# A change to a kernel

A Trainium2 kernel in raw Bass. Each change is traced through the code before it is run; then its result is given, and at the end why.

## The inputs

From the reference program:

~~~python
D_MODEL = 1024
BATCH = 1
SEQ = 256
DEPTH = 1
CONV_DIM = 1024
CONV_WIDTH = 3
DIFF_HEADS = 8
DIFF_HEAD_DIM = 64
DIFF_V_DIM = 2 * DIFF_HEAD_DIM
Q_BLOCK = 128
N_BUCKETS = 32
MAX_DISTANCE = 128
MEM_LEN = 256
CROSS_HEADS = 4
CROSS_HEAD_DIM = D_MODEL // CROSS_HEADS
PEER_HEADS = 8
N_KEYS = 128
N_EXPERTS = N_KEYS * N_KEYS
PEER_TOPK = 16
PEER_DK = 256
PEER_DK_HALF = PEER_DK // 2
PEER_CHUNK = 128
IN_SPLITS = [CONV_DIM, CONV_DIM, CONV_DIM,
             DIFF_HEADS * 2 * DIFF_HEAD_DIM,
             DIFF_HEADS * 2 * DIFF_HEAD_DIM,
             DIFF_HEADS * DIFF_V_DIM,
             D_MODEL, D_MODEL]
IN_COLS = sum(IN_SPLITS)
DEPTH_2 = 2
N_A = DEPTH_2 // 2
N_B = DEPTH_2 - N_A
HEAD_DIM = 64
MIX_WIDTH = D_MODEL
MEM_HEADS = 4
MEM_WIDTH = MEM_HEADS * HEAD_DIM
MAIN_WIDTH = MIX_WIDTH - MEM_WIDTH
POOL_WINDOWS = (2, 4, 8, 16)
POOL_GROUPS = len(POOL_WINDOWS)
POOL_GROUP_DIM = MAIN_WIDTH // POOL_GROUPS
SWA_Q_HEADS = MAIN_WIDTH // HEAD_DIM
WINDOW = 128
def setup_inputs(seed=0):
    out = dict(first_inputs(seed))
    for name, value in second_inputs(seed + 1).items():
        if name != "x":
            out[name + "_2"] = value
    return out
def setup_inputs(seed=0):
    import zlib
    import numpy as np
    out = dict(_drawn_inputs(seed))
    spreads = {}
    factors = {'lambda_q1': 5.273,
     'lambda_k2': 8.0,
     'subln_g': 6.29,
     'norm_cross_g': 8.0,
     'norm_mem_g': 8.0,
     'norm_ffn_g': 8.0,
     'w_pq': 3.941,
     'sub_keys': 3.964,
     'peer_u': 4.354,
     'peer_v': 3.938,
     'norm_mix_2': 4.254,
     'pool_scale_2': 4.228,
     'kv_norm_2': 8.0,
     'k_norm_2': 8.0,
     'q_norm_2': 23.104,
     'mem_norm_2': 8.0,
     'mem_q_norm_2': 8.0,
     'mem_k_norm_2': 8.0,
     'sinks_2': 64.0,
     'norm_mlp_2': 5.459}
    for name, (base, spread) in spreads.items():
        noise = np.random.default_rng([zlib.crc32(name.encode()), seed]).standard_normal(out[name].shape)
        drawn = base * np.exp(spread * noise) if base else spread * noise
        out[name] = __import__('jax').numpy.asarray(drawn.astype(out[name].dtype))
    for name, factor in factors.items():
        out[name] = (out[name] * factor).astype(out[name].dtype)
    return out
~~~

## The kernel

This version passes the check below. Parts that the changes do not touch are left out, as marked.

~~~python
import math
from contextlib import ExitStack
import numpy as np
import concourse.bass as bass
from concourse import mybir
F32 = mybir.dt.float32
F32R = mybir.dt.float32r
I32 = mybir.dt.int32
U32 = mybir.dt.uint32
ALU = mybir.AluOpType
ACT = mybir.ActivationFunctionType
AX = mybir.AxisListType
P = 128
D = 1024
S = 256
KC = D // P
TB = S // P
CW = 512
HEADS = 8
HD = 64
# ... lines 21 to 26 left out
PAIRS = PH * TOPK
# ... lines 28 to 30 left out
POOL_WINDOWS = (2, 4, 8, 16)
# ... lines 32 to 53 left out
CHUNKS = (["q", "q", "k", "k", "v", "v", "cx", "cx", "cc", "cc", "cb", "cb", "gc", "gc", "ga", "ga"]
          + ["ck", "ck", "cv", "cv", "cout", "cout", "aout", "aout", "mixo", "mixo"]
          + ["cq", "cq", "co", "co", "pq", "pq", "pq", "pq"]
          + ["mkva", "mkvb", "ina", "ina", "outa", "outa"] + ["upa"] * 8 + ["downa"] * 8
          + ["kvb", "inb", "inb", "outb", "outb"] + ["upb"] * 8 + ["downb"] * 8)
NCHUNK = len(CHUNKS)
NHALF = 2 * NCHUNK
WIDE = ("v", "cv", "mixo", "co", "outa", "outb", "downa", "downb")
MEMORY = ("mkva", "mkvb")
PAIRED = ("q", "k", "cx", "ck", "cq", "upa", "upb")
# ... lines 64 to 69 stand in the diff
SPARE = 2 * CHUNKS.index("pq") % RAW
def ring():
    first, later = 2 * CHUNKS.index("pq"), 2 * CHUNKS.index("ina")
    slot, turn, before = [], [], []
# ... lines 74 to 86 left out
ROOT_LATER = ("cross", "ffn", "mlpa", "mixb", "mlpb")
ROOTED = [n for n in FIRST_CHUNK if n not in ROOT_LATER]
# ... lines 89 to 94 left out
def plan():
    lin, last, misc, early = {}, {}, {}, {}
    lin_uses, misc_uses = [0] * 4, [0] * 4
    def place(where, uses, key, bank=None):
        bank = len(where) % 4 if bank is None else bank
        where[key] = 4 * uses[bank] + bank
        uses[bank] += 1
# ... lines 102 to 136 left out
    def m(*name):
        place(misc, misc_uses, name, len(misc) % 2 if name[0] == "sc" else None)
# ... lines 139 to 145 left out
        for key in between:
# ... lines 147 to 173 left out
    for h in range(PH):
        m("sc", h)
    for l in "ab":
        for j in range(4):
# ... lines 178 to 184 stand in the diff
    norm("mlpa")
    norm("mixb")
    m("kr")
    for j in range(2):
# ... lines 189 to 192 left out
    return lin, last, misc, early
def build(nc, x_in, mem_in, mem2_in, wstream, experts, vecs_in, bc_in, final_g, rel_in, keys_in, pool_in,
          consts_in, onehot_in, cnt_in, scratch, out):
    LIN, LAST, MISC, EARLY = plan()
    ctx = ExitStack()
    with ctx:
# ... lines 199 to 201 left out
        def sem(name):
            sems[name] = ctx.enter_context(nc.semaphore(name))
            return sems[name]
# ... lines 205 to 210 left out
        op_hi, op_lo = op[:, 0], op[:, 1]
# ... lines 212 to 217 left out
        arena = sb("arena", [P, 21508])
        ident = consts[:, 0:P]
        mean128 = consts[:, P:2 * P]
        mean64 = consts[:, 2 * P:3 * P]
        iota16 = consts[:, 3 * P:3 * P + TOPK]
        def part(at, *shape):
            n = int(np.prod(shape))
            v = arena[:, at:at + n]
            if len(shape) == 2:
                v = v.rearrange("p (a b) -> p a b", a=shape[0])
            if len(shape) == 3:
                v = v.rearrange("p (a b c) -> p a b c", a=shape[0], b=shape[1])
            if len(shape) == 4:
                v = v.rearrange("p (a b c d) -> p a b c d", a=shape[0], b=shape[1], c=shape[2])
            return v
        prob = part(18432, 4, TB, S)
        prob_t = part(20480, 2, 2 * S)
        root_diag = part(18432, TB, P)
# ... lines 236 to 243 left out
        bias = part(14336, HEADS, S)
# ... lines 245 to 252 left out
        junk = part(16384, KC, S)
# ... lines 254 to 256 left out
        keys = raw[:, SPARE, :, :].rearrange("p a (b k) -> p (a b) k", b=2)
        rows = part(0, GSLOTS, 2 * D)
        score = part(16384, TB, 2 * PH, NKEYS)
        staged = [part(at, 2, S) for at in 2 * [19456, 19968] + 2 * [16384, 16896]]
# ... lines 261 to 266 stand in the diff
        raw2 = part(13568, KC, S)
        q_swa = part(0, 2, KC, S)
        k_swa = part(4096, 2, S)
        sqk = part(13568, 4, S)
# ... lines 271 to 273 left out
        query_root = part(17664, 4, 8)
# ... lines 275 to 278 left out
        gfin = part(16384, D)
        x_gained = part(17408, D)
# ... lines 281 to 312 left out
        small = sb("small", [P, 16])
# ... lines 314 to 319 left out
        norm_hi = sem("norm_hi")
        norm_lo = sem("norm_lo")
# ... lines 322 to 327 left out
        lin_free = [sem(f"lin_free{i}") for i in range(4)]
        misc_full = sem("misc_full")
        misc_free = [sem(f"misc_free{i}") for i in range(4)]
# ... lines 331 to 341 left out
        scores_ready = sem("scores_ready")
        gfin_in = sem("gfin_in")
        pool_in_s = sem("pool_in_s")
        alibi_in = sem("alibi_in")
# ... lines 346 to 351 stand in the diff
        v_zeros = sem("v_zeros")
        query_gains = sem("query_gains")
        out_s = sem("out_s")
        dve_chain = sem("dve_chain")
# ... lines 356 to 361 left out
        root_ready = sem("root_ready")
# ... lines 363 to 389 left out
        acc_used = sem("acc_used")
# ... lines 391 to 398 left out
        def lin_bank(key):
            return banks[LIN[key] % 4]
        def misc_bank(key):
            return banks[4 + MISC[key] % 4]
        def wait_lin(eng, key):
            if key in EARLY:
                eng.wait_ge(first_block_done, EARLY[key])
            else:
                eng.wait_ge(half_done, LAST[key])
        def wait_misc(eng, key):
            eng.wait_ge(misc_full, MISC_ORDER[key] + 1)
        def empty_lin(ins, key):
            ins.then_inc(lin_free[LIN[key] % 4], 1)
        def empty_misc(ins, key):
            ins.then_inc(misc_free[MISC[key] % 4], 1)
        def lin_emptied(eng, key):
            eng.wait_ge(lin_free[LIN[key] % 4], LIN[key] // 4 + 1)
        def misc_emptied(eng, key):
            eng.wait_ge(misc_free[MISC[key] % 4], MISC[key] // 4 + 1)
        def gain(name):
            a, n = VEC[name]
            return vecs[:, a:a + n]
        NORMS = ["mix", "mem", "mem2", "cross", "ffn", "final", "mixa", "mlpa", "mixb", "mlpb"]
        def stats(n):
            st = stat[:, NORMS.index(n) % 2, :]
            return st[:, 0:4].rearrange("p (t j) -> p t j", t=TB), st[:, 8:10], st[:, 10:12], st[:, 12:14]
# ... lines 425 to 431 left out
        def norm_pairs(n, k=0):
            return 4 * OPERANDS.index((n, k))
# ... lines 434 to 437 left out
        n_units = n_items = 0
        for kind, items, group in (("diff", HEADS, 2), ("cross", CROSS_HEADS, 1), ("mema", MEM_HEADS, 1),
                                   ("swa", SWA_HEADS, 1), ("memb", MEM_HEADS, 1)):
# ... lines 441 to 447 stand in the diff
            ins.then_inc(ready, 1)
        def point(eng, name):
            eng.wait_ge(ready, POINTS.index(name) + 1)
# ... lines 451 to 460 left out
        def _(sp):
            def load(n):
# ... lines 463 to 469 left out
                sp.dma_start(r, wstream[STREAM[n]].rearrange("p (a b) -> p a b", a=KC)).then_inc(landed, 16)
# ... lines 471 to 495 left out
        def _(pool):
            pool.memset(small[:, 14:16], -0.5).then_inc(pool_chain, 1)
            pool.wait_ge(pool_chain, 1)
            def rstd(n, tb=None):
# ... lines 500 to 503 left out
                pool.tensor_tensor(rs[:, c], ms[:, c], small[:, 14:16][:, c], ALU.pow).then_inc(rstd_s, 1)
# ... lines 505 to 528 left out
            for t in (3, 4):
# ... lines 530 to 532 left out
                for level in range(last + 1):
                    dst, src, back = sums[level + 1], sums[level], POOL_WINDOWS[level] // 2
                    pool.tensor_copy(dst[:, t, 0:back], src[:, t, 0:back])
                    step(pool.tensor_tensor(dst[:, t, back:S], src[:, t, back:S], src[:, t, 0:S - back], ALU.add))
                for lo, hi, group in window_parts(t):
                    ins = pool.tensor_tensor(w0[lo:hi, t, :], sums[group + 1][lo:hi, t, :], cnt[lo:hi, t, :], ALU.mult)
# ... lines 539 to 556 left out
        def _(act):
# ... lines 558 to 563 left out
            def high_parts(upto):
                for n in range(halves[0], min(upto, NHALF)):
                    act.wait_ge(raw_in[SLOT[n]], 16 * (TURN[n] + 1))
                    if n >= HI:
                        act.wait_ge(half_done, n - HI + 1)
                    act.activation(w_hi[:, n % HI, :, :], raw[:, SLOT[n], :, :], ACT.Copy).then_inc(hi_ready, 1)
                halves[0] = max(halves[0], upto)
            def product(key):
                high_parts(LAST[key] + 2)
                wait_lin(act, key)
# ... lines 574 to 580 left out
            def high_rows(n, gain_, buf, k=0, tiles=range(4)):
                for j in tiles:
# ... lines 583 to 585 left out
                    for f in range(2):
                        t = 2 * j + f
                        e = act.activation(op_hi[:, buf, t, :], misc_bank(("xT", n, j))[:, f * S:(f + 1) * S], ACT.Copy,
                                           scale=gain(gain_)[:, t:t + 1])
                    e.then_inc(norm_hi, 1)
            def squares_and_rows(n, weight, buf, gain_=None):
                def square(c, tb):
                    lin_emptied(act, (weight, 2 * c + tb))
                    act.activation(junk[:, 4 * tb + 2 * c:4 * tb + 2 * c + 2, :],
                                   x[:, tb, c * CW:(c + 1) * CW].rearrange("p (a b) -> p a b", a=2), ACT.Square,
                                   accum_out=stats(n)[0][:, tb, c:c + 1]).then_inc(squares, 1)
# ... lines 597 to 607 left out
            def exps(kind, u):
# ... lines 609 to 618 left out
                for qb in range(TB):
                    n = seen_keys(kind, qb)
                    scale = {}
                    if kind == "cross":
                        scale = dict(scale=roots_of("cross")[:, qb:qb + 1])
                    if kind in ("mema", "swa", "memb"):
                        scale = dict(scale=query_inv.rearrange("p a b -> p (a b)")[:, query_at(kind, u, qb)])
                    e = act.activation(prob[:, r, qb, 0:n], src[:, qb, 0:n], ACT.Exp, **scale,
                                       bias=nmax[:, r, qb:qb + 1], accum_out=ssum[:, r, qb:qb + 1])
# ... lines 628 to 644 left out
            def attention(kind, items, group, lag, fill=(), between=None, after=None, begun=False):
# ... lines 646 to 651 left out
                for i in range(items):
# ... lines 653 to 660 left out
                    elif after:
                        free_prob(kind, i + lag, group)
                        exps(after, i + lag - items)
                    if i < len(fill) and fill[i]:
# ... lines 665 to 675 stand in the diff
                e = act.activation(dst, src, ACT.Copy, scale=scale) if scale is not None \
                    else act.activation(dst, src, ACT.Copy)
                empty_lin(e, key)
            sum_squares("mix", x, lambda tb: act.wait_ge(x_in_s[tb], 16))
            high_parts(1)
            act.wait_ge(vecs_in_s, 16)
            high_rows("mix", "mix", 0)
            point(act, "zeros")
            for j in range(4):
# ... lines 685 to 688 left out
                chain(act, act.activation(q_half[0:HD, 0, 2 * j:2 * j + 2, :], src[0:HD], ACT.Copy,
                                          scale=HD ** -0.5), act_chain)
                act.activation(q_half[HD:P, 1, 2 * j:2 * j + 2, :], src[HD:P], ACT.Copy, scale=HD ** -0.5)\
                   .then_inc(queries_ready, 1)
            act.wait_ge(squares, squares_of("mix"))
# ... lines 694 to 722 left out
            act.activation(small[:, 2:4], small[:, 0:2], ACT.Exp).then_inc(lam_exps, 1)
# ... lines 724 to 733 left out
            def gate_sigmoid(name, dst):
                for j in range(4):
                    lin_emptied(act, (name, j))
                act.activation(dst[:, :, :], dst[:, :, :], ACT.Sigmoid).then_inc(gates_ready, 1)
# ... lines 738 to 743 left out
            act.activation(sub_mean, means, ACT.Identity, bias=small[0:HEADS, 8:9]).then_inc(sub_means, 1)
# ... lines 745 to 776 left out
            act.sem_inc(gelu_ready, 1)
# ... lines 778 to 797 left out
            def weigh_rows(k):
                s = k % GSLOTS
                act.wait_ge(dot_ready, k + 2)
                act.activation(gact[:, s:s + 2], dots[:, s:s + 2], ACT.Gelu,
                               scale=stats("ffn")[3][:, k // PAIRS:k // PAIRS + 1]).then_inc(gelu_ready, 1)
                act.wait_ge(gelu_ready, k // 2 + 2)
                act.wait_ge(row_free, k + 2)
                for e in range(2):
                    at = k % PAIRS + e
                    act.activation(wact[:, s + e:s + e + 1], gact[:, s + e:s + e + 1], ACT.Copy,
                                   scale=weight[:, k // PAIRS, at:at + 1]).then_inc(wact_ready, 1)
                act.wait_ge(wact_ready, k + 2)
                for e in range(2):
                    act.activation(diag[:, s + e, :], ident, ACT.Copy, scale=wact[:, s + e:s + e + 1])\
                       .then_inc(diag_ready, 1)
            def square_block(n, tb, src, dst):
                act.activation(dst, src, ACT.Square, accum_out=stats(n)[1][:, tb:tb + 1]).then_inc(squares, 1)
            def high_block(tb, j):
                for f in range(2):
# ... lines 817 to 823 stand in the diff
                wait_misc(act, key)
                if l == 1 and j == 0:
                    act.wait_ge(hf_ready, 2)
                for f in range(2):
                    t = 2 * j + f
                    e = act.activation(mem_hi[l][:, t, :], misc_bank(key)[:, f * S:(f + 1) * S], ACT.Copy,
                                       scale=gain("mem2" + "ab"[l])[:, t:t + 1])
                e.then_inc(norm_hi, 1)
# ... lines 832 to 839 left out
            def root_memory(l):
                key = ("mkr", "ab"[l])
                wait_misc(act, key)
                empty_misc(act.activation(mem_root[:, 2 * l:2 * l + 2, :],
                                          misc_bank(key).rearrange("p (a b) -> p a b", a=2), ACT.Sqrt,
                                          bias=small[:, 9:10]), key)
            def memory_work(k):
# ... lines 847 to 863 left out
                if k == 148:
                    act.wait_ge(norm_lo, norm_pairs("mem2", 1) + 4)
# ... lines 866 to 876 left out
            for n in range(TB * PH):
                for j in range(0, TOPK, 2):
# ... lines 879 to 882 left out
                    if n == TB * PH - 1 and j == 10:
                        act.wait_ge(early_turned, 1)
                        for i in range(4):
                            e = high_block(0, i)
                        e.then_inc(early_hi, 1)
                if n == PH - 1:
                    act.dma_start(gfin, bass.AP(final_g.tensor, 0, [[0, P], [1, D]])).then_inc(gfin_in, 16)
                if n == PH:
                    act.wait_ge(acc_used, 2)
                    square_block("final", 0, x[:, 0, :], x_gained)
# ... lines 893 to 908 stand in the diff
                                          bias=small[:, 9:10]), key)
            def mlp(l):
                wt = "up" + l
                for j in range(16):
                    high_parts(LAST[(wt, 2 * j)] + HI)
                    h = hidden[:, 2 * j:2 * j + 2, :]
                    lin_emptied(act, (wt, 2 * j))
                    lin_emptied(act, (wt, 2 * j + 1))
                    chain(act, act.activation(h, h, ACT.Relu), act_chain)
                    act.activation(h, h, ACT.Square).then_inc(hidden_ready, 1)
            def pool_high(g, j):
                t = 3 * g + j
                wait_misc(act, ("pool", g, j))
                act.activation(op_hi[:, 1, t, :], misc_bank(("pool", g, j))[:, 0:S], ACT.Copy,
                               scale=gain("pool")[:, t:t + 1]).then_inc(pool_hi, 1)
# ... lines 924 to 931 left out
            def query_roots(key, j):
                wait_misc(act, key)
                if key[0] == "qr":
                    by_token(key, j, ACT.Sqrt)
                    return
                empty_misc(act.activation(query_root[:, j, :], misc_bank(key)[:, 0:8], ACT.Sqrt,
                                          bias=small[:, 9:10]), key)
            def by_token(key, j, f):
                act.wait_ge(eps_ready, 1)
                for tb in range(TB):
                    c = slice(4 * tb, 4 * tb + 4)
                    e = act.activation(query_root[:, j, c], misc_bank(key)[:, c], f, bias=small[:, tb:tb + 1])
                empty_misc(e, key)
# ... lines 945 to 956 stand in the diff
            pool_high(0, 1)
            exps("mema", 3)
            high_parts(LAST[("ina", 3)] + 1)
# ... lines 960 to 963 left out
            high_parts(LAST[("ina", 3)] + 2)
# ... lines 965 to 978 left out
            for tb in range(TB):
                for c in range(2):
                    e = act.activation(v_swa[:, tb, :, c, c * HD:(c + 1) * HD], v[:, tb, :, c, :], ACT.Copy,
                                       scale=roots_of("mixb")[:, tb:tb + 1])
            empty_lin(e, ("kvb", 1))
            lin_emptied(act, ("kvb", 0))
            act.activation(sqk[:, 0:2, :], k_swa[:, :, :], ACT.Square).then_inc(head_sq, 1)
# ... lines 986 to 1010 left out
        def _(pe):
            state = {"half": 0, "misc": 0}
            def fill_misc(key):
                assert MISC_ORDER[key] == state["misc"], key
                state["misc"] += 1
                j = MISC[key]
                if j >= 4:
                    pe.wait_ge(misc_free[j % 4], j // 4)
                return misc_bank(key)
            def lin_bank_free(key):
                j = LIN[key]
                if j >= 4:
                    pe.wait_ge(lin_free[j % 4], j // 4)
            def half_chunk(by_feature, src, hi_made=None, lo_made=None, first=True, last=True, between=None,
# ... lines 1025 to 1034 left out
                for ks in (range(4), range(4, KC)) if amid else (range(KC),):
                    if amid and ks[0]:
                        amid()
                    for r in range(2):
                        if r and between:
                            between()
                        for turn, (w, a) in enumerate(((hi, op_hi), (lo, op_hi), (hi, op_lo))):
                            if r == 0 and turn == 1:
                                pe.wait_ge(lo_ready, n + 1)
                            for kc in ks:
# ... lines 1045 to 1053 left out
                                mm = pe.matmul(lin_bank(key)[:, tokens_], l, m, start=start, stop=stop,
                                               skip_group_check=bool(amid) or not (first and last))
# ... lines 1056 to 1085 left out
            def paired_half(src, hi_made=None, lo_made=None, amid=None):
# ... lines 1087 to 1091 left out
                for ks in (range(4), range(4, KC)) if amid else (range(KC),):
# ... lines 1093 to 1095 left out
                    for r in range(2):
# ... lines 1097 to 1103 left out
                        for kc in ks:
                            if r == 0 and hi_made:
                                hi_made(kc)
                                pe.matmul(high, hi[:, kc, f], op_hi[:, src, kc, :], start=(kc == 0), stop=False,
                                          skip_group_check=True)
# ... lines 1109 to 1355 left out
            pe.wait_ge(raw_in[SPARE], 16 * SLOT[:2 * CHUNKS.index("pq")].count(SPARE) + 16)
            scores_of_keys(0)
            pe.sem_inc(row_free, GSLOTS)
# ... lines 1359 to 1362 left out
            def turn_block(tb, src):
                mms = []
                for j in range(4):
                    for f in range(2):
                        at = (2 * j + f) * P
                        mm = pe.matmul(misc_bank(("xT", "mixa", j))[:, f * S + tb * P:f * S + (tb + 1) * P],
                                       src[:, at:at + P], root_diag[:, tb, :], start=True, stop=True,
                                       skip_group_check=True)
                    mms.append(mm)
                return mms
            def memory_turns(l):
                for j in range(4):
# ... lines 1375 to 1377 left out
                    if j == 0 and l == 0:
                        pe.wait_ge(raw_in[SPARE], 16 * SLOT[:2 * CHUNKS.index("pq")].count(SPARE) + 32)
                        pe.wait_ge(root_ready, TB * ROOTED.index("mem2") + TB)
                    for tb in range(TB):
# ... lines 1382 to 1385 left out
                        if tb == TB - 1:
                            mm.then_inc(misc_full, 1)
# ... lines 1388 to 1392 left out
            def memory_means(l):
# ... lines 1394 to 1396 left out
                pe.matmul(b, mean64, mem_sq[:, 2 * l:2 * l + 2, :], start=True, stop=True).then_inc(misc_full, 1)
# ... lines 1398 to 1424 left out
            for tb in range(TB):
                sums = row_sums[tb]
                for k in range(tb * PAIRS, (tb + 1) * PAIRS):
                    s = k % GSLOTS
                    at = k % PAIRS
                    pe.wait_ge(diag_ready, k + 1)
                    for n in range(2):
                        mm = pe.matmul(sums[:, n, :], diag[:, s, :], rows[:, s, D + n * CW:D + (n + 1) * CW],
                                       start=(at == 0), stop=(at == PAIRS - 1), skip_group_check=True)
# ... lines 1434 to 1439 stand in the diff
                            fill_misc(("xT", "mixa", j))
                        pe.wait_ge(root_ready, TB * ROOTED.index("mixa") + 1)
                        turn_block(0, x[:, 0, :])[-1].then_inc(early_turned, 1)
            def mlp(l, last_turns, next_norm=None):
# ... lines 1444 to 1446 left out
                for g in range(4):
                    k = dict(first=(g == 0), last=(g == 3))
                    if g == 3 and next_norm:
                        return product_and_norm((g + 1) % 2, "down" + l, next_norm, **split_made(f"hidden{l}{g}"), **k)
# ... lines 1451 to 1461 stand in the diff
                    for f in range(2):
                        at = 4 * tb + 2 * f
                        mm = pe.matmul(b[:, at:at + 2], sq2[:, t0 + f, tb * P:(tb + 1) * P], mean64[:, 0:P:HD],
# ... lines 1465 to 1470 stand in the diff
            half_chunk(True, 0, between=query_means_a)
            half_chunk(True, 0)
            def pool_block(g, j):
                if g == 0 and j == 0:
                    point(pe, "pool0")
# ... lines 1476 to 1485 left out
                mm.then_inc(misc_full, 1)
# ... lines 1487 to 1530 left out
            for c in range(2):
                for tb in range(TB):
                    at = c * S + tb * P
                    mm = pe.matmul(b[:, at:at + P], mean128, root_diag[:, tb, :], start=False, stop=True,
                                   skip_group_check=True)
            mm.then_inc(misc_full, 1)
# ... lines 1537 to 1563 left out
        def _(dve):
            def do(ins):
                chain(dve, ins, dve_chain)
# ... lines 1567 to 1572 left out
            def low_parts(upto):
                for n in range(halves[0], min(upto, NHALF)):
                    dve.wait_ge(hi_ready, n + 1)
                    if n >= LO:
                        dve.wait_ge(half_done, n - LO + 1)
                    dve.tensor_tensor(w_lo[:, n % LO, :, :], raw[:, SLOT[n], :, :],
                                      w_hi[:, n % HI, :, :].bitcast(F32), ALU.subtract).then_inc(lo_ready, 1)
                halves[0] = max(halves[0], upto)
            def product(key):
                low_parts(LAST[key] + 1)
                wait_lin(dve, key)
# ... lines 1584 to 1590 left out
            def rows2(ap):
                return ap.rearrange("p (a b) -> p a b", a=2)
# ... lines 1593 to 1600 left out
            def low_row(n, gain_, buf, j, k=0, last=True):
                dve.wait_ge(norm_hi, norm_pairs(n, k) + j + 1)
                for f in range(2):
                    t = 2 * j + f
                    ins = dve.scalar_tensor_tensor(op_lo[:, buf, t, :], misc_bank(("xT", n, j))[:, f * S:(f + 1) * S],
# ... lines 1606 to 1610 left out
                    dve.sem_inc(misc_free[MISC["xT", n, j] % 4], 1)
# ... lines 1612 to 1627 left out
            def add_piece(weight, j, times=None):
# ... lines 1629 to 1632 left out
                if times is None:
                    ins = dve.tensor_tensor(xs, lin_bank(key), xs, ALU.add)
                else:
                    ins = dve.scalar_tensor_tensor(xs, lin_bank(key), times[:, tb:tb + 1], xs, ALU.mult, ALU.add)
# ... lines 1637 to 1652 left out
            def maxima(kind, u, bias_ap=None, sink=None):
# ... lines 1654 to 1658 left out
                if bias_ap is not None:
                    for qb in range(TB):
                        n = seen_keys(kind, qb)
                        ins = dve.tensor_tensor(prob[:, r, qb, 0:n], b[:, qb, 0:n], bias_ap[:, S - n:S], ALU.add)
# ... lines 1663 to 1671 left out
                if kind == "cross":
                    do(ins)
                    ins = dve.tensor_tensor(nmax[:, r, :], nmax[:, r, :], stats("cross")[3], ALU.mult)
# ... lines 1675 to 1782 left out
            empty_misc(dve.tensor_copy(bias_row, misc_bank(("bias",))[0:8, 0:BIAS_ROW]), ("bias",))
# ... lines 1784 to 1947 left out
            def add_rows(tb):
                dve.wait_ge(row_free, GSLOTS + (tb + 1) * PAIRS)
                for n in range(2):
                    xs = x[:, tb, n * CW:(n + 1) * CW]
                    dve.tensor_tensor(xs, row_sums[tb][:, n, :], xs, ALU.add).then_inc(acc_used, 1)
            def memory_low(l, j):
                key = ("xT", "mem2" + "ab"[l], j)
                dve.wait_ge(norm_hi, norm_pairs("mem2", l) + j + 1)
                if j == 0:
                    dve.wait_ge(hf_ready, 2) if l == 0 else dve.wait_ge(half_done, LAST[("mkva", 1)])
                for f in range(2):
                    t = 2 * j + f
                    ins = dve.scalar_tensor_tensor(mem_lo[l][:, t, :], misc_bank(key)[:, f * S:(f + 1) * S],
                                                   gain("mem2" + "ab"[l])[:, t:t + 1], mem_hi[l][:, t, :].bitcast(F32),
                                                   ALU.mult, ALU.subtract)
                ins.then_inc(norm_lo, 1)
                dve.wait_ge(norm_lo, norm_pairs("mem2", l) + j + 1)
                dve.sem_inc(misc_free[MISC[key] % 4], 1)
# ... lines 1966 to 1971 left out
            def memory_work(k):
# ... lines 1973 to 1977 left out
                if k == 84:
                    low_parts(LAST[("mkva", 1)])
                if k in (89, 91, 93, 95):
                    memory_low(0, (k - 89) // 2)
                if k == 120:
                    low_parts(LAST[("mkvb", 0)])
                if k == 132:
                    low_parts(LAST[("mkvb", 1)])
                if k in (135, 137, 139, 141):
# ... lines 1987 to 1992 stand in the diff
            for h in range(AHEAD):
                dve.wait_ge(scores_ready, h + 1)
                top_experts(0, h)
                low_parts(LAST[("pq", 2 + h)])
            for n in range(TB * PH):
# ... lines 1998 to 2018 left out
                if n == PH + 3:
                    dve.wait_ge(gfin_in, 16)
                    dve.wait_ge(rstd_s, roots_before(("final", 0)) + 1)
                    at_point(dve.scalar_tensor_tensor(x[:, 0, :], x[:, 0, :], stats("final")[3][:, 0:1], gfin,
                                                      ALU.mult, ALU.mult), "h0")
                if n == PH + 4:
                    mean_of_block("mixa", 0, 2)
                if n == PH + 6:
                    dve.wait_ge(rstd_s, roots_before(("mixa", 0)) + 1)
                    dve.tensor_scalar(root_diag[:, 0, :], ident, stats("mixa")[3][:, 0:1], None, ALU.mult)\
                       .then_inc(root_ready, 1)
            def low_block(tb, j):
                for f in range(2):
# ... lines 2032 to 2038 stand in the diff
            for j in range(4):
# ... lines 2040 to 2052 stand in the diff
            mean_of_block("mixa", 1, 4)
            dve.wait_ge(rstd_s, roots_before(("mixa", 1)) + 1)
# ... lines 2055 to 2069 stand in the diff
                do(dve.tensor_copy(dst[:, t:t + 1, 0:back], src[:, t:t + 1, 0:back]))
                do(dve.tensor_tensor(dst[:, t:t + 1, back:S], src[:, t:t + 1, back:S], src[:, t:t + 1, 0:S - back],
                                     ALU.add))
            def windows(t, point_=None):
                last = (t * P + P - 1) // POOL_GROUP
                sums = u_pool, w0, w1, w0, w1
# ... lines 2076 to 2079 left out
                ins = dve.tensor_tensor(w0[:, t, :], w0[:, t, :], u_pool[:, t, :], ALU.subtract)
                at_point(ins, point_) if point_ else do(ins)
            def pool_low(g, j):
                t, key = 3 * g + j, ("pool", g, j)
                dve.wait_ge(pool_hi, t + 1)
                empty_misc(dve.scalar_tensor_tensor(op_lo[:, 1, t, :], misc_bank(key)[:, 0:S],
                                                    gain("pool")[:, t:t + 1],
                                                    op_hi[:, 1, t, :].bitcast(F32), ALU.mult, ALU.subtract), key)
            def query_inverses(key, j):
                misc_emptied(dve, key)
                do(dve.reciprocal(query_inv[:, j, :], query_root[:, j, :]))
# ... lines 2091 to 2101 stand in the diff
                    lo = HD * (h % 2)
                    return lo, lo + HD, 1, t0 + h // 2, S
                return f
            def take_memory_head(h):
                take("mema", h, half_tile(SWA_TILES))
# ... lines 2107 to 2112 stand in the diff
            pool_low(0, 0)
            pool_low(0, 1)
            low_parts(LAST[("ina", 3)] + 1)
            normalise("mema", 2)
            take_memory_head(0)
            normalise("mema", 3)
# ... lines 2119 to 2125 stand in the diff
            take_memory_head(3)
            pool_low(1, 1)
            pool_low(1, 2)
            def mlp(l):
                rs = add_and_take("out" + l, "mlp" + l, "mlp" + l, 0)
                do(dve.tensor_tensor(stats("mlp" + l)[1], rs, rs, ALU.mult))
                up_done = LAST[("up" + l, 31)]
                for g in range(4):
                    if g < 2:
                        sum_tiles("up" + l, range(6) if g == 0 else range(6, 16), hidden)
                    dve.wait_ge(hidden_ready, 16 * "ab".index(l) + 4 * (g + 1))
# ... lines 2137 to 2146 left out
            dve.memset(v_swa[:, :, :, 1, 0:HD], 0.0).then_inc(v_zeros, 1)
# ... lines 2148 to 2150 left out
            dve.tensor_scalar(small[:, 0:TB], stats("mixb")[2], 1e-6, None, ALU.mult).then_inc(eps_ready, 1)
# ... lines 2152 to 2156 left out
            dve.tensor_scalar(small[:, 11:12], gain("mqnb"), HD ** -0.5, None, ALU.mult).then_inc(query_gains, 1)
# ... lines 2158 to 2208 left out
    columns = {"mix": tiles(i["norm_mix_g"][0]), "cross": tiles(i["norm_cross_g"][0]),
               "mem": tiles(i["norm_mem_g"][0]), "ffn": tiles(i["norm_ffn_g"][0]),
               "mixa": tiles(i["norm_mix_2"][0]), "mixb": tiles(i["norm_mix_2"][1]),
               "mlpa": tiles(i["norm_mlp_2"][0]), "mlpb": tiles(i["norm_mlp_2"][1]), "kv": tiles(i["kv_norm_2"]),
               "mem2a": tiles(i["mem_norm_2"][0]), "mem2b": tiles(i["mem_norm_2"][1]),
               "conv": tiles(i["conv_w"][0]), "subln": i["subln_g"][0].reshape(P, 1),
# ... lines 2215 to 2262 left out
~~~

## The check

Each version is built for the chip and then run in the instruction-level simulator with its race detector on. The run must end, and the outputs must be finite and agree with the reference within bounds. A version can fail by a data race, a semaphore race, a deadlock, NaN or inf, wrong values, a read of memory that it has not written, or a refusal by the build. The simulator fills memory that was never written with NaN and refuses most reads of bytes that still belong to an earlier tile.

## Change 1, to the kernel above

~~~diff
--- before.py
+++ after.py
@@ -64,6 +64,7 @@
 FIRST_CHUNK = {"mix": CHUNKS.index("q"), "mem": CHUNKS.index("ck"), "cross": CHUNKS.index("cq"),
                "ffn": CHUNKS.index("pq"), "mem2": CHUNKS.index("mkva"), "mixa": CHUNKS.index("ina"),
                "mlpa": CHUNKS.index("upa"), "mixb": CHUNKS.index("kvb"), "mlpb": CHUNKS.index("upb")}
+MIXA_GAIN = ("mixa", "mix")
 STREAM = list(range(NHALF))
 _at = 2 * CHUNKS.index("ina")
 STREAM[_at:_at + 4] = [_at + 3, _at, _at + 1, _at + 2]
@@ -178,7 +179,9 @@
             place(misc, misc_uses, ("xT", "mem2" + l, j), j % 2)
     for i, l in enumerate("ab"):
         place(misc, misc_uses, ("mkr", l), i)
+    place(misc, misc_uses, ("gf",), 2)
     norm("mixa")
+    m("rho")
     m("mqr", "a")
     for name in MIXER_A:
         m(*name)
@@ -261,6 +264,7 @@
         u_pool = part(0, SWA_TILES, S)
         win = part(2048, 2, SWA_TILES, S)
         cnt = part(5120, SWA_TILES, S)
+        root_row = part(11520, P)
         pool_w = part(6656, 2 * len(POOL_BLOCKS), P)
         mq_half = part(8448, 2, 2, S)
         sq2 = part(11520, KC, S)
@@ -346,6 +350,7 @@
         slope_diags = sem("slope_diags")
         late_windows = sem("late_windows")
         memory_roots = sem("memory_roots")
+        inputs_taken = sem("inputs_taken")
         eps_ready = sem("eps_ready")
         key_eps = sem("key_eps")
         swa_out = sem("swa_out")
@@ -441,7 +446,7 @@
             UNIT0[kind], ITEM0[kind] = n_units, n_items
             n_units += items * group
             n_items += items
-        POINTS = ["zeros", "kmem_a", "kmem_b", "h0", "xg", "mq", "pool0", "pool5", "k_swa"]
+        POINTS = ["zeros", "kmem_a", "kmem_b", "h0", "gains", "xg", "mq", "rho", "pool0", "pool5", "k_swa"]
         def at_point(ins, name):
             assert POINTS[count.setdefault("point", 0)] == name, name
             count["point"] += 1
@@ -665,11 +670,8 @@
                         fill[i]()
                     if kind in ("diff", "mema"):
                         turned(kind, i)
-            def copy_lin(key, dst, scale=None, ahead=True):
-                if ahead:
-                    product(key)
-                else:
-                    wait_lin(act, key)
+            def copy_lin(key, dst, scale=None):
+                product(key)
                 src = lin_bank(key)
                 if len(dst.shape) == 3:
                     src = src.rearrange("p (a b) -> p a b", a=2)
@@ -817,7 +819,7 @@
                     t = 2 * j + f
                     e = act.activation(op_hi[:, 0, t, tb * P:(tb + 1) * P],
                                        misc_bank(("xT", "mixa", j))[:, f * S + tb * P:f * S + (tb + 1) * P], ACT.Copy,
-                                       scale=gain("mixa")[:, t:t + 1])
+                                       scale=gain(MIXA_GAIN[tb])[:, t:t + 1])
                 return e
             def memory_high(l, j):
                 key = ("xT", "mem2" + "ab"[l], j)
@@ -893,16 +895,17 @@
                 if n == PH + 3:
                     point(act, "h0")
                     square_block("mixa", 0, x[:, 0, :], x_gained)
+            point(act, "gains")
+            for j in range(4):
+                wait_misc(act, ("xT", "mixa", j))
+                high_block(1, j).then_inc(norm_hi, 1)
             act.wait_ge(acc_used, 4)
             square_block("final", 1, x[:, 1, :], xn[:, 0, :])
+            high_parts(LAST[("ina", 1)])
             point(act, "xg")
             square_block("mixa", 1, x_gained, xn[:, 1, :])
             act.dma_start(pool_w, pool_in.rearrange("p (a b) -> p a b", b=P)).then_inc(pool_in_s, 16)
             act.dma_start(cnt[:, :, :], cnt_in.rearrange("p (a b) -> p a b", a=SWA_TILES)).then_inc(pool_in_s, 16)
-            for j in range(4):
-                wait_misc(act, ("xT", "mixa", j))
-                high_block(1, j).then_inc(norm_hi, 1)
-            high_parts(LAST[("ina", 1)])
             def roots(key, dst):
                 wait_misc(act, key)
                 empty_misc(act.activation(dst, misc_bank(key).rearrange("p (a b) -> p a b", a=2), ACT.Sqrt,
@@ -945,12 +948,25 @@
             point(act, "mq")
             take_queries(("ina", 0), slice(6, 8), mq_half, small[:, 10:11])
             high_parts(LAST[("ina", 0)] + 2)
-            query_roots(("mqr", "a"), 0)
-            copy_lin(("ina", 1), u_pool[:, 0:2, :])
-            copy_lin(("ina", 2), u_pool[:, 2:4, :])
+            wait_misc(act, ("rho",))
+            empty_misc(act.activation(root_row, misc_bank(("rho",))[:, 0:P], ACT.Copy, scale=float(P)), ("rho",))
+            key = ("mqr", "a")
+            wait_misc(act, key)
+            act.activation(query_root[:, 0, 0:4], misc_bank(key)[:, 0:4], ACT.Sqrt, bias=small[:, 9:10])
+            point(act, "rho")
+            empty_misc(act.activation(query_root[:, 0, 4:8], misc_bank(key)[:, 4:8], ACT.Sqrt, bias=small[:, 13:14]),
+                       key)
+            def take_inputs(i):
+                wait_lin(act, ("ina", i))
+                src = lin_bank(("ina", i)).rearrange("p (a b) -> p a b", a=2)
+                act.activation(u_pool[:, 2 * i - 2:2 * i, 0:P], src[:, :, 0:P], ACT.Copy).then_inc(inputs_taken, 1)
+            high_parts(LAST[("ina", 1)] + 2)
+            take_inputs(1)
+            high_parts(LAST[("ina", 2)] + 2)
+            take_inputs(2)
             exps("mema", 0)
             exps("mema", 1)
-            copy_lin(("ina", 3), u_pool[:, 4:6, :], ahead=False)
+            take_inputs(3)
             exps("mema", 2)
             turned("mema", 0)
             pool_high(0, 0)
@@ -1434,6 +1450,13 @@
                     mm.then_inc(row_free, 1)
                     if k == 5 * TOPK - 2:
                         token_rows_of(1)
+                    if k == 200:
+                        pe.wait_ge(gfin_in, 16)
+                        b = fill_misc(("gf",))
+                        for t in range(KC):
+                            mm = pe.matmul(b[:, 2 * t:2 * t + 2], gfin[:, t * P:(t + 1) * P], ident[:, 0:2],
+                                           start=True, stop=True, skip_group_check=True)
+                        mm.then_inc(misc_full, 1)
                     memory_work(k)
                     if k == TB * PAIRS - 8:
                         for j in range(4):
@@ -1451,11 +1474,14 @@
                     tokens((g + 1) % 2, **split_made(f"hidden{l}{g}"), **k)
                     tokens((g + 1) % 2, **k)
             pe.wait_ge(early_lo, 1)
-            point(pe, "xg")
-            pe.wait_ge(root_ready, TB * ROOTED.index("mixa") + 2)
-            for mm in turn_block(1, x_gained):
-                mm.then_inc(misc_full, 1)
-            pe.wait_ge(acc_used, 4)
+            for c in range(2):
+                pe.wait_ge(acc_used, 3 + c)
+                for j in (2 * c, 2 * c + 1):
+                    for f in range(2):
+                        at = (2 * j + f) * P
+                        mm = pe.transpose(misc_bank(("xT", "mixa", j))[:, f * S + P:(f + 1) * S], x[:, 1, at:at + P],
+                                          ident)
+                    mm.then_inc(misc_full, 1)
             def query_means(key, t0):
                 b = fill_misc(key)
                 for tb in range(TB):
@@ -1465,6 +1491,9 @@
                                        start=True, stop=True, skip_group_check=True)
                 mm.then_inc(misc_full, 1)
             def query_means_a():
+                pe.wait_ge(root_ready, TB * ROOTED.index("mixa") + 2)
+                b = fill_misc(("rho",))
+                pe.matmul(b[:, 0:P], mean128, root_diag[:, 1, :], start=True, stop=True).then_inc(misc_full, 1)
                 pe.wait_ge(head_sq, 3)
                 query_means(("mqr", "a"), 6)
             half_chunk(True, 0, **normed("mixa"))
@@ -1987,6 +2016,12 @@
                     memory_low(1, (k - 135) // 2)
                 if k in (184, 186):
                     norm_memory((k - 184) // 2)
+                if k == 206:
+                    wait_misc(dve, ("gf",))
+                    at_point(dve.tensor_tensor(gain("mix"), misc_bank(("gf",))[:, 0:2 * KC:2], gain("mixa"), ALU.mult),
+                             "gains")
+                    point(dve, "gains")
+                    dve.sem_inc(misc_free[MISC["gf",] % 4], 1)
                 if k == 224:
                     low_parts(LAST[("mkvb", 1)] + 1)
             low_parts(LAST[("pq", 1)])
@@ -2032,7 +2067,7 @@
                     t, c = 2 * j + f, slice(tb * P, (tb + 1) * P)
                     ins = dve.scalar_tensor_tensor(op_lo[:, 0, t, c],
                                                    misc_bank(("xT", "mixa", j))[:, f * S + tb * P:f * S + (tb + 1) * P],
-                                                   gain("mixa")[:, t:t + 1], op_hi[:, 0, t, c].bitcast(F32),
+                                                   gain(MIXA_GAIN[tb])[:, t:t + 1], op_hi[:, 0, t, c].bitcast(F32),
                                                    ALU.mult, ALU.subtract)
                 return ins
             dve.wait_ge(early_hi, 1)
@@ -2040,13 +2075,22 @@
                 ins = low_block(0, j)
             ins.then_inc(early_lo, 1)
             add_rows(1)
+            for j in range(4):
+                dve.wait_ge(norm_hi, norm_pairs("mixa") + j + 1)
+                low_block(1, j).then_inc(norm_lo, 1)
+                dve.wait_ge(norm_lo, norm_pairs("mixa") + j + 1)
+                dve.sem_inc(misc_free[MISC["xT", "mixa", j] % 4], 1)
             dve.wait_ge(gfin_in, 16)
             dve.wait_ge(acc_used, 4)
             at_point(dve.tensor_tensor(x_gained, x[:, 1, :], gfin, ALU.mult), "xg")
             mean_of_block("final", 1, 3)
             final_root, mixa_root = stats("final")[3][:, 1:2], stats("mixa")[3][:, 1:2]
+            do(dve.memset(mq_half[HD:P, 0, :, :], 0.0))
+            do(dve.memset(mq_half[0:HD, 1, :, :], 0.0))
+            at_point(dve.tensor_scalar(small[:, 10:11], gain("mqna"), HD ** -0.5, None, ALU.mult), "mq")
             dve.wait_ge(rstd_s, roots_before(("final", 1)) + 1)
             do(dve.tensor_tensor(small[:, 12:13], final_root, final_root, ALU.mult))
+            low_parts(LAST[("ina", 1)])
             dve.wait_ge(squares, squares_of("ffn") + 4)
             ss = stats("mixa")[1][:, 1:2]
             do(dve.tensor_tensor(ss, ss, small[:, 12:13], ALU.mult))
@@ -2055,15 +2099,16 @@
             dve.tensor_scalar(root_diag[:, 1, :], ident, mixa_root, final_root, ALU.mult, ALU.mult)\
                .then_inc(root_ready, 1)
             do(dve.tensor_scalar(x[:, 1, :], x_gained, final_root, None, ALU.mult))
-            for j in range(4):
-                dve.wait_ge(norm_hi, norm_pairs("mixa") + j + 1)
-                low_block(1, j).then_inc(norm_lo, 1)
-                dve.wait_ge(norm_lo, norm_pairs("mixa") + j + 1)
-                dve.sem_inc(misc_free[MISC["xT", "mixa", j] % 4], 1)
-            low_parts(LAST[("ina", 1)])
-            do(dve.memset(mq_half[HD:P, 0, :, :], 0.0))
-            do(dve.memset(mq_half[0:HD, 1, :, :], 0.0))
-            at_point(dve.tensor_scalar(small[:, 10:11], gain("mqna"), HD ** -0.5, None, ALU.mult), "mq")
+            at_point(dve.tensor_scalar(small[:, 13:14], stats("mixa")[2][:, 1:2], stats("final")[2][:, 1:2], 1e-6,
+                                       ALU.mult, ALU.mult), "rho")
+            def root_inputs(i):
+                key = ("ina", i)
+                wait_lin(dve, key)
+                misc_emptied(dve, ("rho",))
+                do(dve.tensor_tensor(u_pool[:, 2 * i - 2:2 * i, P:S], rows2(lin_bank(key))[:, :, P:S],
+                                     root_row.unsqueeze(1).broadcast_to([P, 2, P]), ALU.mult))
+                dve.wait_ge(inputs_taken, i)
+                dve.sem_inc(lin_free[LIN[key] % 4], 1)
             dve.wait_ge(pool_in_s, 32)
             w0, w1 = win[:, 0], win[:, 1]
             def window(dst, src, t, back):
@@ -2091,11 +2136,11 @@
                 do(dve.tensor_scalar(query_neg[:, j, :], query_inv[:, j, :], -1.0, None, ALU.mult))
             low_parts(LAST[("ina", 1)] + 1)
             query_inverses(("mqr", "a"), 0)
-            lin_emptied(dve, ("ina", 1))
+            root_inputs(1)
             windows(0)
             windows(1)
             low_parts(LAST[("ina", 2)] + 1)
-            lin_emptied(dve, ("ina", 2))
+            root_inputs(2)
             windows(2, "pool0")
             def half_tile(t0):
                 def f(h):
@@ -2107,6 +2152,7 @@
             maxima("mema", 0)
             maxima("mema", 1)
             normalise("mema", 0)
+            root_inputs(3)
             maxima("mema", 2)
             normalise("mema", 1)
             maxima("mema", 3)
@@ -2119,7 +2165,6 @@
             pool_low(0, 2)
             take_memory_head(1)
             pool_low(1, 0)
-            lin_emptied(dve, ("ina", 3))
             windows(SWA_TILES - 1, "pool5")
             low_parts(LAST[("ina", 3)] + 2)
             take_memory_head(2)
~~~

### Trace

1. The diff, in order.
- `MIXA_GAIN = ("mixa", "mix")`: block 1 uses the "mix" gain columns.
- `plan`: key `("gf",)` in misc bank 2 before `norm("mixa")`; `m("rho")` before `m("mqr", "a")`. Later banks shift.
- `root_row = part(11520, P)`, over the start of `sq2`. New semaphore `inputs_taken`. Points "gains" and "rho".
- `copy_lin` loses `ahead`. `high_block` and `low_block` choose the gain by `tb`.
- ACT: block 1's high parts and `high_parts(LAST[("ina", 1)])` move earlier; a `root_row` copy, a split root and `take_inputs` replace three `copy_lin` calls.
- PE: `gf` matmuls at k == 200; transposes of `x[:, 1, ...]` replace `turn_block(1, x_gained)`; a rho matmul precedes `query_means`.
- DVE: gain product at k == 206, low parts moved before "xg", memsets and "mq" earlier, `small[:, 13:14]`, and `root_inputs` replacing `lin_emptied`.

2. Is the algebra right? Block 1 is now transposed unscaled with gain gfin·mixa. The missing token factor is `mixa_root`·`final_root`, exactly what `root_diag[:, 1, :]` holds. The rho matmul gives (1/128)·root at token column m in every partition, and `scale=float(P)` restores it. `root_inputs` multiplies columns P:S of the inputs. Queries stay unscaled, so their inverse root needs eps/ρ², and `small[:, 13:14]` is ms_mixa·ms_final·1e-6, the form line 2151 uses for mixb. `query_means` puts block 1 at `at` = 4..7, which are the columns 4:8 given the new bias. The values agree.

3. Does `gf` hold the gain? `gfin[p, t*128+m]` is the same in all partitions p, by the DMA step of 0. The product with `ident[:, 0:2]` gives g at columns 2t and 2t+1, and `0:2*KC:2` selects eight. Each `start=True` clears bits and leaves data, by the PSUM page of the Trainium skill, so all eight pairs survive. The DVE instruction has one PSUM input, which is legal.

4. Can the `gf` bank still hold row sums of block 0? The definition of `row_sums` is left out. PE at k = 200 has passed `diag_ready` >= 201; ACT's diag work for k = 200 follows its `act.wait_ge(acc_used, 2)` at n == PH = 8. Both block-0 additions therefore precede the bank 2 write on any placement. Block 1's sums cannot lie in misc banks: the four mixa keys already occupy all four from k = 248, while those sums accumulate.

5. Does k == 206 deadlock? DVE needs PE's k = 200, which needs `weigh_rows(200)`, with `dot_ready` 202. DVE has produced dots past 201 by then, and ACT's "h0" point comes at n = 11, k ≤ 191, earlier. The mkr keys must be filled by about DVE k = 186, since `norm_memory` is there, so the order of `gf` fits. The exact PE lines of `memory_work` are left out.

6. Is "mix" still needed by anyone? The first block's `high_rows` read it long before, ordered through `norm_hi`; its low rows are DVE's own reads, covered by DVE's wait on `norm_lo`. ACT waits `point(act, "gains")`; DVE waits `point(dve, "gains")` in place. The point order by DVE is h0 (n = 11), gains (n = 12), xg, mq, rho, matching the list.

7. The transposes. c = 0 waits `acc_used` 3 and reads columns 0..511 for j = 0, 1; c = 1 waits 4 and reads 512..1023 for j = 2, 3. `early_lo` shows block 0's reads of those banks are complete. `misc_full` rises once per j; ACT reads bank j while PE writes another bank. The later write of `x[:, 1, :]` on DVE follows the waits on all four `norm_hi` values, which follow the transposes.

8. Does moving `high_parts` and `low_parts` close a cycle? Let H be the first ina half. ACT makes halves H and H+1 before "xg"; these await DMA and older halves. PE's half H needs op parts, all made before "xg" on DVE. The rho matmul sits in half H+1 after `root_ready`, which DVE issues after `low_parts` for H and H+1. ACT waits rho only after "mq" and the queries. No cycle shows.

9. `root_diag` lies at 18432, where `prob` begins. Might `exps("mema", 0)` overwrite it before the rho matmul reads it? ACT passes `wait_misc(act, ("rho",))` first, so the read is complete. `root_row` occupies 11520..11647, tile 0 of `sq2`; the query work here uses tiles 6 and 7. Rows that lay there were consumed before `acc_used` 4. `small` column 13 has no other printed user.

10. Input banks. `take_inputs(i)` reads columns 0:P of each half of the lin bank on ACT; `root_inputs(i)` reads P:S on DVE, writing disjoint parts of `u_pool`. DVE waits `inputs_taken` only after its own read. So for i = 1, nothing orders the two reads of one bank. The PSUM page says ScalarE and VectorE reads of one bank × quadrant at one time collide on silicon, disjoint columns included. Both engines wait only `wait_lin`, and DVE also waits rho. As a memory race there is none: no write is involved. Whether the simulator's detector counts two reads of a bank as a conflict is not shown; this stays an open possibility.

11. Lin release: DVE's `sem_inc(lin_free)` follows its chained read and `inputs_taken` i, so PE cannot refill early, and Pool's windows, if they wait on `lin_free` (lines left out), see both halves. `windows(0)` follows `root_inputs(1)`, whose wait covers ACT's half; `windows(5)` follows `root_inputs(3)`. At i = 3, ACT needs exps 0 and 1, whose maxima precede `root_inputs(3)` on DVE; weights reach H+3 through `low_parts(LAST[("ina", 2)] + 1)`. That wait ends.

12. Split root: the first activation on columns 0:4 carries no increment, but ACT is strict FIFO and the second's increment follows, as in `by_token`; DVE reads after it.

13. Weighing: algebra, points, bank releases and aliasing close on printed lines. The riskiest access is the unordered pair of reads in `take_inputs` and `root_inputs`; the bank's refill is closed by `dve.wait_ge(inputs_taken, i)` before `lin_free`, but read against read is left open. It would be a bank conflict if counted. Since no bytes are written there, the forecast is a pass, with B as the main alternative.

Verdict before the run: it passes the check (chance of passing: 64 in 100).

### Result

The version failed with a data race.

~~~text
RaceCondition: Single-core race (core 0)
WRITE(arena) without proper synchronization with prior op READ(arena) which is DVE instruction #1458, but this WRITE is only synchronized with DVE instructions through #1457.
Prior Instruction I-14129 : DVE TensorScalarPtr out=[dt.float32@x_set+1024:[[2048, 128], [1, 1024]]] in=[dt.float32@arena_set+17408:[[21508, 128], [1, 1024]], dt.float32@stat_set+27:[[28, 128], [1, 1]]] op0=AluOpType.mult reverse0=False op1=AluOpType.bypass reverse1=False apply_transpose=False is_tensor_scalar_addr=False is_scalar_tensor_tensor=False is_tensor_tensor_scan=False negate_second_output=False  update:S[dve_chain]++1
Current Instruction I-3327 : ACT Activation wait:S[misc_full]>=91 out=[dt.float32@arena_set+17664:[[21508, 128], [1, 4]]] in=[dt.float32@banks3_set:[[1024, 128], [1, 4]], dt.float32@small_set+9:[[16, 128], [1, 1]], 1, 0] func=ActivationFunctionType.Sqrt 
~~~

## Trying a fix

The message sets an ACT Sqrt that writes four columns from arena 17664 against DVE instruction #1458, which reads arena 17408 for 1024 columns and writes `x[:, 1, :]`. The write is the new activation into `query_root[:, 0, 0:4]`, as `query_root = part(17664, 4, 8)`. The read is that of `x_gained = part(17408, D)` in `x[:, 1, :] = x_gained * final_root`. Before the change, "mq" was signalled after that read, so `point(act, "mq")` covered it. The change signals "mq" earlier. The wait `misc_full` >= 91 reaches DVE only through `root_ready` on `root_diag`, the instruction just before, #1457. `point(act, "rho")` stands after the first Sqrt. A repair must put a wait past the read before that Sqrt; "rho" follows the chained read, so moving its wait up suffices and keeps "mq" early.

~~~diff
--- before.py
+++ after.py
@@ -953,6 +953,6 @@
             key = ("mqr", "a")
             wait_misc(act, key)
+            point(act, "rho")
             act.activation(query_root[:, 0, 0:4], misc_bank(key)[:, 0:4], ACT.Sqrt, bias=small[:, 9:10])
-            point(act, "rho")
             empty_misc(act.activation(query_root[:, 0, 4:8], misc_bank(key)[:, 4:8], ACT.Sqrt, bias=small[:, 13:14]),
                        key)
~~~

Both Sqrt writes now follow "rho", which DVE signals after the chained read of `x_gained`. No count or space changes. DVE reaches "rho" without anything ACT does after "mq", so the moved wait closes no cycle. Other overlays of 17408 to 18431 are printed only in part. The remaining risk is a fault that this one hid, in the left-out window lines or in the paired reads of an input bank, which step 10 left open. Chance of passing: 84 in 100.

The patched version failed with a data race.

~~~text
PsumBankConflict: PSUM bank conflict (core 0): DVE READ(banks0) and the earlier Activation READ(banks0) both use PSUM bank 1, partitions 0-31, and nothing orders them: the earlier instruction is Activation instruction #948 and engine DVE is only synchronized with Activation instructions through #946. Two engines may not access one 2048-byte PSUM bank within the same 32-partition quadrant at the same time, reads included and whether or not their bytes overlap (here partitions 0-127 on Activation and 0-127 on DVE): the bank is one single-ported RAM per partition and the hardware does not arbitrate. On trn2 the NEFF runs to completion and NRT reports TRAINIUM_NC_ERROR_TYPE_PSUM_COLLISION (NRT_EXEC_COMPLETED_WITH_ERR, code 1004), a colliding read can return corrupted data and a colliding Activation or DVE write is mostly dropped; measured for every pairing of a PE write, an Activation read or write and a DVE read or write in one block, clean across quadrants and across banks. Order the two with a semaphore wait, or put them on different banks. (neuron-cc's scheduler fences such pairs, in
~~~

### A second try, on top of the first

The race on `query_root` is gone, so the first cause and its patch hold; a second fault that it hid now shows. This is the point that step 10 of the trace left open. ACT #948 and a DVE instruction both read `banks0`, bank 1, on partitions 0 to 127, and DVE is synchronized with ACT only through #946. These are most likely the `Copy` in `take_inputs(1)` and the `tensor_tensor` in `root_inputs(1)`, both added by the change. The first reads columns 0:P of each half, the second P:S, both after `wait_lin`. DVE waits `inputs_taken` only after its own read. The check counts reads of one bank and quadrant as a conflict. A wait between them is needed; moving the existing one before the read orders all three pairs, i = 1, 2 and 3.

~~~diff
--- before.py
+++ after.py
@@ -2106,7 +2106,7 @@
                 wait_lin(dve, key)
                 misc_emptied(dve, ("rho",))
+                dve.wait_ge(inputs_taken, i)
                 do(dve.tensor_tensor(u_pool[:, 2 * i - 2:2 * i, P:S], rows2(lin_bank(key))[:, :, P:S],
                                      root_row.unsqueeze(1).broadcast_to([P, 2, P]), ALU.mult))
-                dve.wait_ge(inputs_taken, i)
                 dve.sem_inc(lin_free[LIN[key] % 4], 1)
             dve.wait_ge(pool_in_s, 32)
~~~

DVE now reads each input bank after ACT's read of it, and `lin_free` still rises after both. No new cycle can arise: the same wait stood right behind a read on which no step of ACT before `inputs_taken` depends. Counts are unchanged. The `("xT", "mixa", j)` banks shared by ACT and DVE for block 1 are ordered by `norm_hi`. What remains is a later hidden fault, in the windows or the values of block 1. Chance of passing: 85 in 100.

The patched version passed the check.

The pass confirms both orders: the root write after DVE's read of `x_gained`, and DVE's bank read after ACT's. The patched version was not run on a chip. The patches cure both faults; the last gives up the overlap of `take_inputs(i)` with the multiply in `root_inputs(i)`, and keeps the rest of the change. That the pair in the second message is the one for i = 1 stays a guess, since lines that fix the numbering are left out.

## Why change 1 failed

Two rules decide the case. Engines order only through semaphores, by the message and the Trainium skill's overview. Before the change the "mq" `at_point` stood behind the read of `x_gained`, and `point(act, "mq")` came before ACT's root, so that wait protected the bytes. A chip has the same open overwrite: if ACT's write lands before DVE's read, it corrupts `x[:, 1, :]`. No run shows whether it does.

The second rule is from the PSUM page of the Trainium skill: ScalarE and VectorE may not access one bank in one quadrant at the same time, reads against reads and disjoint columns included. Before the change only ACT's `copy_lin` took these input banks, and DVE just waited in `lin_emptied`, so there was no second reader to order. The change brought in the pair.

The trace in hindsight. Step 12 is true as far as it goes, but it stopped short. It checked that the first `query_root[:, 0, 0:4]` activation would be finished before DVE reads it, but never asked what its bytes held before. Step 9 took aliases only for `root_diag` and `root_row`, and step 8 placed ACT's wait after "mq" without asking which later access the moved point had protected. Comparing the two `part` offsets and following the order of `root_ready`, the `x_gained` read and "rho" would have shown the gap; all are printed.

Step 10 was right that the ACT and DVE reads of one PSUM bank are unordered, and right about the rule on silicon. The second run settled what it left open: the check counts two reads. Step 13 still let the pair pass because no bytes are written, which the rule does not ask for. Its claim that aliasing closes on printed lines was false. Its choice of the bank reads as the riskiest access named a real fault, but not the one that the check met first.

To carry over. When a change moves a semaphore point earlier on one engine, list the accesses it used to follow and check each against later accesses by every engine that waits on the point, where at least one of the two writes, comparing the address ranges of aliased buffers. Two different engines among TensorE, ScalarE and VectorE that access one PSUM bank and quadrant also need an order, even where both only read.
